# A change to a kernel

A Trainium2 kernel in Tile. Each change is traced through the code before it is run; then its result is given, and at the end why.

## The inputs

From the reference program:

~~~python
D_MODEL = 1024
BATCH = 1
SEQ = 512
DEPTH = 1
N_MEM = 256
Q_BLOCK = 128
RMS_EPS = 1e-6
NEG_INF = -1e30
ROPE_THETA = 10000.0
POS_OFFSET_MAX = 1024
DIFF_HEADS = 8
DIFF_HALF_DIM = 32
DIFF_V_DIM = 2 * DIFF_HALF_DIM
DIFF_QK_WIDTH = DIFF_HEADS * 2 * DIFF_HALF_DIM
DIFF_WIDTH = DIFF_HEADS * DIFF_V_DIM
MLA_HEADS = 8
MLA_Q_RANK = 256
MLA_KV_RANK = 128
MLA_NOPE_DIM = 64
MLA_ROPE_DIM = 32
MLA_QK_DIM = MLA_NOPE_DIM + MLA_ROPE_DIM
MLA_V_DIM = 64
MLA_WIDTH = MLA_HEADS * MLA_V_DIM
MIX_WIDTH = DIFF_WIDTH + MLA_WIDTH
IN_SPLITS = (DIFF_QK_WIDTH,
             2 * DIFF_QK_WIDTH,
             2 * DIFF_QK_WIDTH + DIFF_WIDTH,
             2 * DIFF_QK_WIDTH + DIFF_WIDTH + MLA_Q_RANK,
             2 * DIFF_QK_WIDTH + DIFF_WIDTH + MLA_Q_RANK + MLA_KV_RANK)
IN_PROJ_WIDTH = IN_SPLITS[-1] + MLA_ROPE_DIM
MEM_HEADS = 4
MEM_HEAD_DIM = 128
MEM_WIDTH = MEM_HEADS * MEM_HEAD_DIM
N_GROUPS = 4
EXPERTS_PER_GROUP = 8
N_EXPERTS = N_GROUPS * EXPERTS_PER_GROUP
def setup_inputs(seed=0):
    out = dict(first_inputs(seed))
    for name, value in second_inputs(seed + 1).items():
        if name != "x":
            out[name + "_2"] = value
    return out
def setup_inputs(seed=0):
    import zlib
    import numpy as np
    out = dict(_drawn_inputs(seed))
    spreads = {}
    factors = {'diff_lambda_q2': 3.245,
     'diff_lambda_k2': 7.009,
     'norm_cross_g': 8.0,
     'norm_mem_g': 5.101,
     'b_group_router': 5.846,
     'b_expert_router': 3.158,
     'ln_mix_2': 3.029,
     'ln_ffn_2': 2.937,
     'ln_mem_2': 8.0,
     'gdn_norm_2': 5.245,
     'swa_sinks_2': 35.524,
     'ln_kv_2': 8.0}
    for name, (base, spread) in spreads.items():
        noise = np.random.default_rng([zlib.crc32(name.encode()), seed]).standard_normal(out[name].shape)
        drawn = base * np.exp(spread * noise) if base else spread * noise
        out[name] = jnp.asarray(drawn.astype(out[name].dtype))
    for name, factor in factors.items():
        out[name] = (out[name] * factor).astype(out[name].dtype)
    return out
~~~

## The kernel

This version passes the check below. Parts that the changes do not touch are left out, as marked.

~~~python
from contextlib import ExitStack
import numpy as np
import concourse.bass as bass
import concourse.tile as tile
# ... lines 5 to 10 stand in the diff
AX = mybir.AxisListType.X
PSUM = bass.MemoryType.PSUM
P = 128
# ... lines 14 to 19 stand in the diff
HI=0
HS=0
GPOS=2
GG="z0:g2:4"
NB1=0
XE="-"
MSEQ="v0 p1 h0 r0 v1 h1 p2 h2 c0 h3 c1 p3 h4 h5 k1 k0 n0 m0 h6 m1 h7 m2"
PQ=(0,4)
NB0=3
QP=6
BKBG=3
BKG=3
BA=2
BBT=3
BQGT=3
BVB=2
BSZ=2
BPAD=3
GL=5
XTRA=0
RB=8
EB=4
FB=4
SB3=7
PB=3
GSEQ="a0 z0 i0 v0 a1 s0 a2 i1 i2 v1 z1 s1 a3 v2 z2 s2 i3 a4 v3 z3 s3 i4 v4 a5 z4 s4 v5 i5 z5 m0 m1 s5 t0"
SB=2
LAG=2
QB=3
SEQ="m0 m1 q0 k t0 t1 a0 q1 t2 a1 q2 a2 q3 t3 a3 q4 a4 q5 a5"
NW=3
NH=3
MH=2
EPS = 1e-6
def _kc(w):
    k, n = w.shape
    return w.reshape(k // P, P, n).transpose(1, 0, 2)
def _units(w, ncol):
    a = _kc(w)
    n = w.shape[1] // ncol
# ... lines 60 to 65 left out
class Cols:
    def __init__(self):
        self.parts, self.off, self.n = [], {}, 0
    def add(self, name, a):
        a = np.asarray(a)
        if a.ndim == 1:
            a = a[:, None]
        assert a.shape[0] == P, (name, a.shape)
        self.off[name] = (self.n, a.shape[1])
        self.parts.append(a.astype(np.float32, copy=False))
        self.n += a.shape[1]
    def get(self):
        return np.ascontiguousarray(np.concatenate(self.parts, 1))
def _inv_freq(theta, dim):
    e = -np.arange(0, dim, 2, dtype=np.float32) / np.float32(dim)
# ... lines 81 to 85 left out
def constants():
# ... lines 87 to 89 left out
    c.add("ident", np.eye(P))
# ... lines 91 to 114 left out
    c.add("half", np.stack([r < 64, r >= 64], 1))
# ... lines 116 to 119 left out
    c.add("last", np.broadcast_to((r == P - 1)[:, None], (P, P)))
# ... lines 121 to 128 left out
        same = (r[:, None] // (2 * s)) == (r[None, :] // (2 * s))
# ... lines 130 to 143 left out
def pack(inp):
# ... lines 145 to 154 left out
    sm = smalls(g)
# ... lines 156 to 178 left out
    gu = np.concatenate([wg, wu], 2).reshape(16, 2, 4, 2, P, 512).transpose(0, 2, 4, 1, 3, 5)
# ... lines 180 to 191 left out
    for l in range(2):
# ... lines 193 to 199 left out
        gu = g["w_gate_up_2"][l]
        o[f"w_gu{l}"] = _units(np.concatenate(
            [gu.reshape(D, 2, 22, P).transpose(0, 2, 1, 3).reshape(D, 5632)], 1), P)
        dn = g["w_down_2"][l].reshape(2, 11, P, 8, P).transpose(0, 3, 2, 1, 4)
        o[f"w_dn{l}"] = np.ascontiguousarray(dn.reshape(16, P, 11 * P))
    w = g["swa_w_q_2"][0]
    qs = w[:, :768].reshape(D, 12, 64)
    o["w_swa"] = _units(np.concatenate([qs[:, order].reshape(D, 768), w[:, 768:]], 1), P)
# ... lines 208 to 212 left out
def smalls(g):
# ... lines 214 to 222 left out
    for l in range(2):
        s.add(f"ln_mix_2{l}", _fm(g["ln_mix_2"][l]))
        s.add(f"ln_ffn_2{l}", _fm(g["ln_ffn_2"][l]))
# ... lines 226 to 231 left out
class K:
    def __init__(self, tc, d, sm_off, phases=None, dbg=None):
        self.tc, self.nc, self.d = tc, tc.nc, d
        self.sm_off = sm_off
# ... lines 236 to 242 left out
    def on(self, ph):
        return self.phases is None or ph in self.phases
# ... lines 245 to 247 left out
    def cst(self, name, lo=0, hi=None):
        ph, o, n = self.cst_off[name]
        hi = n if hi is None else hi
        return self.cst_t[ph][:, o + lo:o + hi]
    def cst_load(self, pool, ph):
        src = self.d["cst_" + ph]
        self.cst_t[ph] = pool.tile([P, src.shape[1]], F32, name="cst_" + ph)
        self.nc.sync.dma_start(self.cst_t[ph], src)
    def sm(self, name, lo=0, hi=None):
        o, n = self.sm_off[name]
        hi = n if hi is None else hi
        return self.sm_t[:, o + lo:o + hi]
    def room(self, st, *, raw, parts):
        old = getattr(self, "rings", {k: [] for k in ("raw", "hi", "lo")})
        new = {}
        for k in old:
            n = raw if k == "raw" else parts
            p = [st.enter_context(self.tc.tile_pool(name=f"w{k}{len(old[k])}", bufs=n))] if n else []
            new[k] = old[k] + p * n
        self.rings, self.turn = new, {k: 0 for k in new}
        def back():
            self.rings, self.turn = old, {k: 0 for k in old}
        st.callback(back)
    def all_raw(self, st):
        old = self.rings
        r = [old[k] for k in ("raw", "hi", "lo")]
        self.rings = {"raw": sum(r, [])}
        self.turn = {"raw": 0}
        def back():
            self.rings, self.turn = old, {k: 0 for k in old}
        st.callback(back)
# ... lines 279 to 286 left out
    def ahead(self):
        if self.pre and len(self.pend) < NPRE // 2:
            old = self.rings, self.turn
            self.rings, self.turn = {"raw": [self.pre] * NPRE}, {"raw": 0}
            with self.tc.issue_after(self.last_load):
                self.pend.append(self.fetch(self.order.pop(0), 2)[0])
            self.rings, self.turn = old
    def piece(self, kind, dt):
        r = self.rings[kind]
        self.turn[kind] += 1
        return r[(self.turn[kind] - 1) % len(r)].tile([P, 1024], dt, name=kind, tag="w")
    def fetch(self, ap, kper):
        n = ap.shape[-1] // kper
        per = min(kper, 1024 // n)
        if kper % per and kper // per == 1:
            per = -(-kper // 2)
        tiles = []
        for c in range(0, kper, per):
            f = (min(c + per, kper) - c) * n
            t = self.piece("raw", F32)[:, :f]
            self.last_load = self.nc.sync.dma_start(t, ap[:, c * n:c * n + f]).ins
            tiles.append(t)
        return tiles, n, per
    def parts(self, raw):
        tiles, n, per = raw
        out = []
        for t in tiles:
            f = t.shape[1]
            hi, lo = (self.piece(k, F32R)[:, :f] for k in ("hi", "lo"))
            self.split(hi, lo, t, eng=self.lo_eng)
            out.append((hi, lo))
        def at(c, a, b):
            o = (c % per) * n
            return [t[:, o + a:o + b] for t in out[c // per]]
        return at
    def load(self, src, i, kper):
        return self.parts(self.early.pop(0) if self.early else self.fetch(src[i], kper))
    def mm3(self, ps, a, b, first, last):
        mm = self.nc.tensor.matmul
        mm(ps, a[0], b[0], start=first, stop=False)
        mm(ps, a[0], b[1], start=False, stop=False)
        mm(ps, a[1], b[0], start=False, stop=last)
    def split(self, hi, lo, src, scale=None, eng=None):
        nc = self.nc
        if scale is None:
            nc.scalar.activation(hi, src, AF.Copy)
            (eng or nc.vector).tensor_tensor(lo, src, hi.bitcast(F32), OP.subtract)
# ... lines 334 to 339 stand in the diff
        t = self.tiny.tile([P, 32], F32, name="rp", tag=tag)
        nc.vector.tensor_scalar(t[:, :n], sums, scale, EPS, op0=OP.mult, op1=OP.add)
        nc.gpsimd.tensor_tensor(out, t[:, :n], self.mhalf[:, :n], OP.pow)
    def stats(self, chunks, dim, tmp, ntok=T, bank=None, both=False):
        nc = self.nc
        acc = None
        for i, c in enumerate(chunks):
            s = tmp("sqt")[:, :ntok]
            if both and i % 2:
                nc.vector.tensor_tensor(s, c, c, OP.mult)
            else:
                nc.scalar.activation(s, c, AF.Square)
            if acc is None:
# ... lines 353 to 358 stand in the diff
            m = nc.tensor.matmul(ps[:, t:t + 1], acc[:, t * P:(t + 1) * P], self.ones[:, 0:1], start=True, stop=True)
        self.gates = [m.ins]
        rt = self.stat.tile([P, 4], F32, name="rt", tag="rt")[:, :nt]
        self.rpow(rt, ps[:, :nt], 1.0 / dim)
        pb = ps if bank else self.pmm.tile([P, T], F32, name="stb", tag="mm")
        bc = self.stat.tile([P, T], F32, name="rbc", tag="rbc")[:, :ntok]
        self.rows_of(bc, rt, pb)
        return rt, bc
    def rows_of(self, bc, rt, ps):
        nt = rt.shape[1]
        for t in range(nt):
            m = self.nc.tensor.matmul(ps[:, t * P:(t + 1) * P], rt[:, t:t + 1].to_broadcast([P, P]), self.cst("ident"),
                                      start=True, stop=True)
        self.gates.append(m.ins)
        self.rows_done = self.nc.vector.tensor_copy(bc, ps[:, :nt * P]).ins
    def two_norms(self, g1, g2, bank, pool):
        nc = self.nc
        V = nc.vector
        gg = pool.tile([P, 8, 3], F32, name="gg")
        V.tensor_tensor(gg[:, :, 0], self.sm(g1), self.sm(g2), OP.mult)
        V.tensor_tensor(gg[:, :, 1], self.sm(g1), self.sm(g1), OP.mult)
        V.memset(gg[:, :, 2], 1.0)
        hs = self.norm_split(lambda c: gg[:, c, 0:1], [int(k) for k in XE if k != "-"])
        sums = [bank.tile([P, T], F32, name=f"sum{t}", tag=f"sum{t}") for t in range(4)]
        for c in range(8):
            s = self.sq.tile([P, T], F32, name="sqt", tag="sq")
            nc.scalar.activation(s, self.x[c], AF.Square)
            for t in range(4):
                m = nc.tensor.matmul(sums[t][:, 0:2], s[:, t * P:(t + 1) * P], gg[:, c, 1:3], start=c == 0, stop=c == 7)
        r1, rt = pool.tile([P, 4], F32, name="r1"), self.stat.tile([P, 4], F32, name="rt", tag="rt")
        u = self.tiny.tile([P, 32], F32, name="rp", tag="rp")
        for t in range(4):
            V.tensor_scalar(u[:, t:t + 1], sums[t][:, 1:2], 1.0 / D, EPS, op0=OP.mult, op1=OP.add)
        nc.gpsimd.tensor_tensor(r1, u[:, 0:4], self.mhalf[:, 0:4], OP.pow)
        for t in range(4):
            V.scalar_tensor_tensor(u[:, 4 + t:5 + t], sums[t][:, 0:1], 1.0, r1[:, t:t + 1], op0=OP.mult, op1=OP.mult)
        V.tensor_tensor(u[:, 4:8], u[:, 4:8], r1, OP.mult)
        self.rpow(rt, u[:, 4:8], 1.0 / D)
        V.tensor_tensor(rt, rt, r1, OP.mult)
        rbc = self.stat.tile([P, T], F32, name="rbc", tag="rbc")
        rows = lambda: bank.tile([P, T], F32, name="stp", tag="mm")
        self.gates, self.nblk = [m.ins], NB1
        self.rows_of(rbc, rt, rows())
        r1bc = pool.tile([P, T], F32, name="r1bc")
        self.rows_of(r1bc, r1, rows())
        return hs, rt, rbc, r1bc
    def norm_split(self, gname, pool=()):
        gain = gname if callable(gname) else lambda c: self.sm(gname, c, c + 1)
        hs = []
        for c in range(8):
            if c % 4 == 0:
                hi, lo = self.half()
            self.split(hi[:, c % 4], lo[:, c % 4], self.x[c], gain(c), self.nc.gpsimd if c in pool else None)
            hs.append((hi[:, c % 4], lo[:, c % 4]))
        return hs
    def start(self, gname, both=False):
        hs = self.norm_split(gname)
        with self.tc.tile_pool(name="pst", bufs=1, space=PSUM) as q:
            r = (hs,) + self.xstats(q, both)
        self.nblk = 0
        return r
    def xstats(self, bank=None, both=False):
        return self.stats(self.x, D, lambda n: self.sq.tile([P, T], F32, name=n, tag="sq"), bank=bank, both=both)
    def half(self):
        return (self.xs.tile([P, 4, T], F32R, name="xh", tag="xh"), self.xs.tile([P, 4, T], F32R, name="xl", tag="xl"))
    def blk(self, w, j, hs, n=T, gate=None, late=0, bank=None):
        ps = bank or self.pmm.tile([P, T], F32, name="mmp", tag="mm")
        kc = len(hs)
        self.nblk += 1
        for c in range(kc):
            with ExitStack() as st:
                if gate and c >= late:
                    st.enter_context(self.tc.issue_after(gate))
                if self.nblk == 2:
                    st.enter_context(self.tc.issue_after(self.gates[c * 2 // kc]))
                self.mm3(ps[:, :n], w(c, j * P, (j + 1) * P), hs[c], c == 0, c == kc - 1)
        return ps[:, :n]
    def proj(self, src, j, hs, n=T, bank=None, gate=None, late=0):
        return self.blk(self.load(src, j, len(hs)), 0, hs, n, bank=bank, gate=gate, late=late)
    def few(self, w, hs, pool):
        nc = self.nc
        raw = self.fetch(w[0], 8)[0][0].rearrange("p (k n) -> p k n", k=8)
        st = self.piece("hi", F32R).rearrange("p (k n) -> p k n", k=8)
        self.split(st[:, :, 0:64], st[:, :, 64:128], raw)
        ps = self.pmm.tile([P, T], F32, name="mmp", tag="mm")
        for c in range(8):
            for k in range(2):
                nc.tensor.matmul(ps, st[:, c], hs[c][k], start=c + k == 0, stop=c == 7 and k == 1)
        o = pool.tile([P, T], F32, name="fewo", tag="fewo")
        nc.scalar.activation(o, ps, AF.Copy)
        pt = self.pmm.tile([P, T], F32, name="mmp", tag="mm")
        for t in range(4):
            nc.tensor.matmul(pt[:, t * 64:(t + 1) * 64], o[:, t * P:(t + 1) * P], self.cst("i2"), start=True, stop=True)
        return pt[:, 0:256].rearrange("p (a b) -> p a b", a=4)
    def out_proj(self, src, hs):
        for c in range(8):
            ps = self.proj(src, c, hs)
            self.nc.vector.tensor_tensor(self.x[c], ps, self.x[c], OP.add)
    def build(self):
        tc, nc, d = self.tc, self.nc, self.d
        with ExitStack() as st:
            e = lambda **k: st.enter_context(tc.tile_pool(**k))
            self.cp = e(name="const", bufs=1)
            self.stat = e(name="stat", bufs=2)
            self.tiny = e(name="tiny", bufs=3)
            self.xp = e(name="xp", bufs=8)
            self.xs = e(name="xs", bufs=3)
            self.room(st, raw=NW, parts=NH)
            self.sq = e(name="sq", bufs=3)
            self.pmm = e(name="pmm", bufs=2, space=PSUM)
# ... lines 469 to 476 left out
            nc.scalar.activation(cp.tile([P, 32], F32, name="warm"), self.mhalf, AF.Square)
            self.sm_t = cp.tile([P, d["sm"].shape[1]], F32, name="smt")
            nc.sync.dma_start(self.sm_t, d["sm"])
            for c in range(8):
                t = self.xp.tile([P, T], F32, name="x", tag="x")
                nc.sync.dma_start(t, d["xT"][:, c])
                self.x.append(t)
                if self.on("mix") and c in (0, 3):
                    self.early.append(self.fetch(d["w_qk"][0 if c == 0 else 4], 8))
            self.cst_load(cp, "all")
            dp = e(name="kvd", bufs=1, space=bass.MemoryType.DRAM)
# ... lines 488 to 519 left out
    def last_norm(self, gname):
        nc = self.nc
        tmp = lambda n: self.sq.tile([P, T], F32, name=n, tag="sq")
        gain = lambda c: self.sm(gname, c, c + 1)
        out = [t.rearrange("p a (b t) -> p (a b) t", b=2).bitcast(F32) for t in self.half()]
        acc = tmp("acc")
# ... lines 526 to 532 left out
        def write(half, bc):
            o, ts = out[half], slice(half * 256, half * 256 + 256)
            for c in range(8):
                if c in (1, 3):
                    nc.gpsimd.tensor_tensor(o[:, c], self.x[c][:, ts], bc, OP.mult)
                else:
                    nc.vector.scalar_tensor_tensor(o[:, c], self.x[c][:, ts], gain(c), bc, op0=OP.mult, op1=OP.mult)
                if c % 2:
                    (nc.sync if c % 4 > 1 else nc.scalar).dma_start(self.d["out"][:, c - 1:c + 1, ts], o[:, c - 1:c + 1])
        with self.tc.tile_pool(name="pst", bufs=2, space=PSUM) as q:
            for t0 in (0, 256):
                ts = slice(t0, t0 + 256)
                a = acc[:, ts]
                for c in (6, 7):
                    s = tmp("sqt")[:, ts]
                    nc.vector.tensor_tensor(s, self.x[c][:, ts], self.x[c][:, ts], OP.mult)
                    nc.vector.tensor_tensor(a, a, s, OP.add)
                ps = q.tile([P, T], F32, name="stp", tag="mm")
                for t in range(2):
                    m = nc.tensor.matmul(ps[:, t:t + 1], a[:, t * P:(t + 1) * P], self.ones[:, 0:1], start=True, stop=True)
                rt = self.stat.tile([P, 4], F32, name="rt", tag="rt")[:, 0:2]
                self.rpow(rt, ps[:, 0:2], 1.0 / D)
                bc = self.stat.tile([P, T], F32, name="rbc", tag="rbc")[:, 0:256]
                self.rows_of(bc, rt, ps[:, 256:512])
                if t0 == 0:
                    write(0, bc)
                    yield m.ins
                else:
                    write(1, bc)
    def mem_load(self, src, gname):
        nc = self.nc
        raw = [t[:, i * 256:i * 256 + 256] for t in self.fetch(src.rearrange("p a b -> p (a b)"), 8)[0] for i in range(4)]
        hi, lo = self.half()
        hi = hi.rearrange("p a (b t) -> p (a b) t", b=2)
        lo = lo.rearrange("p a (b t) -> p (a b) t", b=2)
        hs = []
        for c in range(8):
            self.split(hi[:, c], lo[:, c], raw[c], self.sm(gname, c, c + 1))
            hs.append((hi[:, c], lo[:, c]))
        rt, bc = self.stats(raw, D,
                            lambda n: self.sq.tile([P, T], F32, name=n, tag="sq"), ntok=256)
        return hs, rt, bc
    def mem_keys(self, m, wk, n, dst):
        nc = self.nc
        hs, rt, bc = m
        for j in range(0, n // P, 2):
            t = self.sq.tile([P, T], F32, name="mk", tag="sq")
            for i in range(2):
                ps = self.proj(wk, j + i, hs, 256)
                nc.vector.tensor_tensor(t[:, i * 256:i * 256 + 256], ps, bc, OP.mult)
            nc.sync.dma_start(dst[0][:, j * 256:j * 256 + 512], t)
    def mem_values(self, m, wv, n, dst):
        hs, rt, bc = m
        out = [self.sq.tile([P, T], F32, name="mv", tag="sq")[:, :n] for t in range(2)]
        for u in range(n // 256):
            self.tok_proj(out, wv, hs, rt, u)
        for t in range(2):
            self.nc.sync.dma_start(dst[1][:, t * n:t * n + n], out[t])
    def mem_kv(self, src, pool, n):
        t = pool.tile([P, 2, 2 * n], F32, name="memkv")
        for k in range(2):
            self.nc.sync.dma_start(t[:, k], src[k])
        return t[:, 0].rearrange("p (a b) -> p a b", b=256), t[:, 1].rearrange("p (a b) -> p a b", b=n)
    def mem_attn(self, q, kv, dh, mh, ml, wk, ps_s, ps_t, ps_o, part=range(4)):
# ... lines 597 to 599 left out
        for t in part:
            ts = slice(t * P, (t + 1) * P)
            po = ps_o.tile([P, 512], F32, name="po", tag="po")
            for pr in range(2):
                hh = (2 * pr, 2 * pr + 1) if dh == P else (pr, pr + 2)
                ps = ps_s.tile([P, 512], F32, name="sc", tag="sc").rearrange("p (a b) -> p a b", a=2)
                mn = self.tiny.tile([P, 4], F32, name="mn", tag="mn")
                sm = self.tiny.tile([P, 4], F32, name="sm", tag="sm")
                ex = wk.tile([P, 2, 256], F32, name="mex", tag="mex")
# ... lines 609 to 611 left out
                nc.vector.tensor_reduce(mn[:, 0:2], ps, AX, OP.min)
                for a in range(2):
                    nc.scalar.activation(ex[:, a], ps[:, a], AF.Exp, bias=mn[:, a:a + 1], scale=-1.0,
                                         accum_out=sm[:, a:a + 1])
                nc.vector.reciprocal(sm[:, 2:4], sm[:, 0:2])
                for a in range(2):
                    nc.vector.tensor_scalar(ex[:, a], ex[:, a], sm[:, 2 + a:3 + a], None, op0=OP.mult)
                pt = ps_t.tile([P, 512], F32, name="pt", tag="pt")
                for a in range(2):
                    for k in range(2):
                        i = 2 * a + k
                        nc.tensor.transpose(pt[:, i * P:(i + 1) * P], ex[:, a, k * P:(k + 1) * P], self.cst("ident"))
                pT = wk.tile([P, 512], F32, name="pT", tag="pT")
                nc.scalar.activation(pT, pt, AF.Copy)
# ... lines 626 to 629 left out
                        i = 2 * a + k
                        nc.tensor.matmul(po[r0:r0 + dh, c * P:(c + 1) * P], vt[:, k, h * dh:(h + 1) * dh],
                                         pT[:, i * P:(i + 1) * P], start=k == 0, stop=k == 1)
            self.split(mh[:, :, ts], ml[:, :, ts], po[:, :nch * P].rearrange("p (c t) -> p c t", c=nch))
    def cross(self):
        tc, nc, d = self.tc, self.nc, self.d
        with ExitStack() as st:
            e = lambda **k: st.enter_context(tc.tile_pool(**k))
            self.room(st, raw=1, parts=1)
            mp = e(name="crp", bufs=1)
            wk = e(name="crw", bufs=2)
            ps_s = e(name="ps_s", bufs=2, space=PSUM)
            ps_t = e(name="ps_t", bufs=2, space=PSUM)
            ps_o = e(name="ps_o", bufs=1, space=PSUM)
            if self.phases and not self.on("mix"):
                m = self.mem_load(d["memT"], "norm_mem_g")
                self.mem_keys(m, d["w_mem_k"], 512, self.kv1d)
                self.mem_values(m, d["w_mem_v"], 512, self.kv1d)
            kv = self.mem_kv(self.kv1d, mp, 512)
            hs, rt, bc = self.start("norm_cross_g")
            q = []
            for j in range(4):
                ps = self.proj(d["w_mem_q"], j, hs)
                self.ahead()
                t = mp.tile([P, T], F32, name=f"mq{j}")
                nc.vector.scalar_tensor_tensor(t, ps, -(128.0 ** -0.5), bc, op0=OP.mult, op1=OP.mult)
                q.append(t)
            mh, ml = self.half()
            self.mem_attn(q, kv, 128, mh, ml, wk, ps_s, ps_t, ps_o)
            hs = [(mh[:, c], ml[:, c]) for c in range(4)]
            for u in range(4):
                w = self.load(d["w_mem_o"], u, 4)
                self.ahead()
                for j in range(2):
                    ps = self.blk(w, j, hs)
                    c = 2 * u + j
# ... lines 666 to 704 stand in the diff
                        for k in range(2):
                            add(w[k], last[k], t, 256, gate, 0 if k else GL)
                        gate = next(end, None)
    def mem_kv2(self):
        d = self.d
        m = self.mem_load(d["mem2T"], "ln_mem_2")
        for l in range(2):
            self.mem_keys(m, d[f"w_mem_k2{l}"], 256, self.kv2d[l])
            self.mem_values(m, d[f"w_mem_v2{l}"], 256, self.kv2d[l])
    def gdn(self):
        tc, nc, d = self.tc, self.nc, self.d
        with ExitStack() as st:
            e = lambda **k: st.enter_context(tc.tile_pool(**k))
            gp = e(name="gdp", bufs=1)
            dp = e(name="gdx", bufs=1, space=bass.MemoryType.DRAM)
            xd = dp.tile([8, P, T], F32, name="xd")
            with tc.tile_pool(name="pst", bufs=1, space=PSUM) as q:
                hs, rt, rbc, r1bc = self.two_norms("norm_final_g", "ln_mix_20", q, gp)
            for c in range(8):
                nc.sync.dma_start(xd[c], self.x[c])
            wk = e(name="gdw", bufs=2)
            p1 = e(name="gp1", bufs=2, space=PSUM)
            p2 = e(name="gp2", bufs=1, space=PSUM)
            p3 = e(name="gp3", bufs=1, space=PSUM)
            bank1 = lambda name: p1.tile([P, 512], F32, name=name, tag="g1")
            v3 = lambda t: t.rearrange("p (a b) -> p a b", a=4)
            F = lambda name, bufs=2: wk.tile([P, 512], F32, name=name, tag=name, bufs=bufs)
            R = lambda name: self.xp.tile([P, 512], F32, name=name, tag="x")
            I = self.cst("ident")
            self.cst_load(gp, "gdn")
            kv2 = self.mem_kv(self.kv2d[0], gp, 256)
            two = lambda ap: ap.unsqueeze(1).to_broadcast([P, 2, P])
            rows = gp.tile([P, 12], F32, name="rows2")
            nc.scalar.dma_start(rows, d["rows2"][:, 0:12].to_broadcast([P, 12]))
            pba = self.few(d["w_gdn_ba"], hs, gp)
            G = lambda name: gp.tile([P, 4, 6], F32, name=name)
# ... lines 741 to 746 left out
            nc.vector.tensor_tensor(ba, pba[:, :, 0:12], rt.unsqueeze(2).to_broadcast([P, 4, 12]), OP.mult)
            mark = {}
            genes = {g.split(":")[0]: g.split(":")[1:] for g in GG.split()}
            def gate_of(k, h):
                g = genes.get(f"{k}{h}")
                return dict(gate=mark[g[0]], late=int(g[1])) if g and g[0] in mark else {}
            def gates():
                nc.vector.tensor_scalar(beta, ba[:, :, 0:6], -80.0, None, op0=OP.max)
                nc.scalar.activation(beta, beta, AF.Exp, scale=-1.0)
# ... lines 756 to 758 left out
                nc.vector.tensor_scalar(hgain, self.sm("gdn_norm_2"), 0.5, None, op0=OP.mult)
                xx = G("xx")
                nc.vector.tensor_tensor(xx, ba[:, :, 6:12], rows[:, 0:6].unsqueeze(1).to_broadcast([P, 4, 6]), OP.add)
                u, s, s2, g = G("uu"), G("ss"), G("s2"), G("gg")
                nc.scalar.activation(u, xx, AF.Abs)
                nc.scalar.activation(u, u, AF.Exp, scale=-1.0)
# ... lines 765 to 777 left out
                nc.vector.scalar_tensor_tensor(g, g, -1.0, ea.unsqueeze(1).to_broadcast([P, 4, 6]), op0=OP.mult, op1=OP.mult)
                ps = bank1("gc")
                m1 = nc.tensor.matmul(ps[:, 0:24], self.cst("triu"), g.rearrange("p a b -> p (a b)"), start=True, stop=True)
                nc.vector.tensor_copy(f2(gc), ps[:, 0:24])
                m2 = nc.tensor.matmul(ps[:, 32:56], self.cst("last"), f2(gc), start=True, stop=True)
                nc.scalar.activation(f2(egl), ps[:, 32:56], AF.Exp)
                nc.vector.tensor_tensor(f2(kgs), ps[:, 32:56], f2(gc), OP.subtract)
# ... lines 785 to 788 left out
                at = [part[:, :, k].rearrange("p h t -> p t h") for k in range(3)]
                nc.vector.tensor_copy(at[0], gc)
                nc.vector.tensor_tensor(rest, gc, at[0].bitcast(F32), OP.subtract)
                nc.vector.tensor_copy(at[1], rest)
                nc.vector.tensor_tensor(at[2], rest, at[1].bitcast(F32), OP.subtract)
# ... lines 794 to 799 left out
                nc.vector.tensor_copy(head3, self.cst("head3")[0:18])
            def bcol(ap):
                return ap.unsqueeze(2).to_broadcast([P, 4, P])
            def conv(ps, blk):
                pad = wk.tile([P, T + 4], F32, name="pad", tag="pad", bufs=BPAD)
# ... lines 805 to 807 left out
                o = self.sm("conv", blk * 4, blk * 4 + 4)
                nc.scalar.activation(y, pad[:, 4:], AF.Copy, scale=o[:, 3:4])
# ... lines 810 to 812 left out
            def silu2(y, t):
                nc.scalar.activation(t, y, AF.Tanh, scale=0.5)
                nc.vector.scalar_tensor_tensor(y, t, 1.0, y, op0=OP.add, op1=OP.mult)
                return y
            def tposes(src, bank):
                pt = bank("tp")
                for t in range(4):
                    nc.tensor.transpose(pt[:, t * P:(t + 1) * P], src[:, t * P:(t + 1) * P], I)
                return pt
            def quads(bank, name, lhs, rhs):
                pq = bank(name)
# ... lines 824 to 827 left out
            def prepare(h):
                w = lambda j: self.proj(d["w_gdn"], 4 * h + j, hs, **gate_of("qk"[j], h))
                small = lambda name, n=4: wk.tile([P, n], F32, name=name, tag=name, bufs=3)
# ... lines 831 to 835 left out
                sq = R("ysq")
# ... lines 837 to 860 left out
                pb = bank1("pb")
# ... lines 862 to 869 left out
                pg = quads(bank1, "pg", kT, kT)
# ... lines 871 to 877 left out
                pg = quads(bank1, "pg", kT, qT)
                BT = F("BT", BBT)
# ... lines 880 to 888 left out
            def gate(h):
# ... lines 890 to 893 left out
            def invert(h, A, Dg):
                room = lambda name, n, bufs=1: wk.tile([P, n], F32, name=name, tag=f"{name}{h % 2}", bufs=bufs)
                bank = lambda name: p2.tile([P, 512], F32, name=name, tag=f"g2{h % 2}")
# ... lines 897 to 904 left out
                X = wk.tile([P, 256], F32, name="X", tag="X", bufs=1)
# ... lines 906 to 931 left out
                inv = T0
                for lv in range(3, 7):
# ... lines 934 to 940 left out
                    split = lambda t: t.rearrange("p (g two s) -> p g two s", two=2, s=s)
# ... lines 942 to 951 left out
                    if lv < 6:
                        inv = tposes(U, bank)
# ... lines 954 to 958 left out
            def solve(h, U, kbg, vb):
# ... lines 960 to 965 left out
                pu = p2.tile([P, 512], F32, name="pu", tag=f"g2{h % 2}")
# ... lines 967 to 971 left out
            def scan(h, wT, uu, kg, qgT, BT, eq, sz, mh, ml):
                S = None
                sm = lambda name: wk.tile([P, P], F32, name=name, tag=name)
                for n in range(4):
                    ts = slice(n * P, (n + 1) * P)
                    pa = p3.tile([P, 512], F32, name="pa", tag="pa")
                    pb = p3.tile([P, 512], F32, name="pb", tag="pb")
# ... lines 979 to 998 left out
                    sq, on, fm = sm("osq"), sm("on"), sm("fm")
# ... lines 1000 to 1015 left out
                def tile(self, shape, dt, name, tag):
                    return bank1(name)
            class Ring:
                def tile(self, shape, dt, name, tag):
                    t = R(name)
                    return t if len(shape) == 2 else t.rearrange("p (a b) -> p a b", a=shape[1])
            class BankO:
                def tile(self, shape, dt, name, tag):
                    return self_.pmm.tile([P, 512], F32, name=name, tag="mm")
# ... lines 1025 to 1032 left out
            tail.append(gp.tile([P, T], F32R, name="mixt"))
# ... lines 1034 to 1036 left out
            for w in GSEQ.split():
# ... lines 1038 to 1045 left out
                if k == "s":
                    _, kbg, kg, qgT, BT, _, eq, _ = hd[h]
# ... lines 1048 to 1060 left out
    def swa_tables(self, pool):
        nc = self.nc
        B = lambda name, dt=F32: self.sq.tile([P, T], dt, name=name, tag="sq")
# ... lines 1064 to 1075 left out
    def swa(self):
        tc, nc, d = self.tc, self.nc, self.d
        V = nc.vector
        hs, rt, rbc = self.start("ln_mix_21")
        with ExitStack() as st:
            e = lambda **k: st.enter_context(tc.tile_pool(**k))
            gp = e(name="swp", bufs=1)
            rp = e(name="swr", bufs=RB)
# ... lines 1084 to 1088 left out
            R = lambda name, dt=F32: rp.tile([P, 512], dt, name=name, tag="r")
# ... lines 1090 to 1124 left out
            def attend(c, q):
                po = ps_o.tile([P, 512], F32, name="po", tag="po")
                mn = self.tiny.tile([P, 2, 4], F32, name="mns", tag="mns")
                sm = self.tiny.tile([P, 2, 4], F32, name="sms", tag="sms")
                sk = self.tiny.tile([P, 2, 4], F32, name="sks", tag="sks")
                for n0 in range(0, 4, 2):
                    pTs = []
                    for a in range(2):
# ... lines 1133 to 1137 left out
                        pt = ps_t.tile([P, 512], F32, name="pt", tag="pt").rearrange("p (a b) -> p a b", a=2)
                        both = slice(n0, n0 + 2)
                        w = [(min(n, 1) + 1) * P for n in (n0, n0 + 1)]
                        for i in range(2):
# ... lines 1142 to 1146 left out
                            nc.scalar.activation(ex[:, i, :nk], ex[:, i, :nk], AF.Exp, bias=mn[:, a, n:n + 1], scale=-1.0,
                                                 accum_out=sm[:, a, n:n + 1])
# ... lines 1149 to 1171 left out
            def late():
                if tail:
                    c, po = tail.pop()
                    hi, lo, i = mix[c]
# ... lines 1176 to 1184 left out
                def tile(self, shape, dt, name, tag):
                    t = R(name)
                    return t if len(shape) == 2 else t.rearrange("p (a b) -> p a b", a=shape[1])
# ... lines 1188 to 1199 left out
    def moe(self):
        tc, nc, d = self.tc, self.nc, self.d
        with ExitStack() as st:
# ... lines 1203 to 1214 left out
            with ExitStack() as s2:
# ... lines 1216 to 1220 left out
                rt, rbc = self.xstats()
# ... lines 1222 to 1235 left out
                def bc(ap, n):
# ... lines 1237 to 1318 left out
            last = len(self.rings["raw"])
# ... lines 1320 to 1336 left out
            def gather(q):
# ... lines 1338 to 1343 left out
                for c in range(0, 8, 2):
                    pgt = self.pmm.tile([P, 512], F32, name="pgt", tag="mm")
# ... lines 1346 to 1365 left out
            def gate_up(p, xg, ms):
# ... lines 1367 to 1373 left out
                sg = sw.tile([P, 256], F32, name="sg", tag="sg")
# ... lines 1375 to 1378 left out
            def down(p, sg):
                ph = p_h.tile([P, 2, P], F32, name="ph", tag="ph")
                for k in range(2):
                    nc.tensor.transpose(ph[:, k], sg[:, k * P:(k + 1) * P], I)
                act = sw.tile([P, 2, P], F32, name="act", tag="act")
                nc.scalar.activation(act, ph, AF.Copy)
                py = p_y.tile([P, 1024], F32, name="py", tag="py")
                for k in range(2):
                    w = weights()
                    for hf in range(2):
                        both(py[:, 512 * hf:512 * hf + 512], act[:, k], w, 512 * hf, k == 0, k == 1)
                return py
# ... lines 1391 to 1399 left out
            sg = gate_up(0, *g)
            for q in range(8):
# ... lines 1402 to 1408 left out
                for a in range(2):
# ... lines 1410 to 1413 left out
                    if p < 15:
                        sg = gate_up(p + 1, *g)
# ... lines 1416 to 1418 left out
    def overflow(self, flag, posm, wt, hs, rbc):
# ... lines 1420 to 1422 left out
        with tc.If(mx >= 64), ExitStack() as st:
# ... lines 1424 to 1435 left out
                nc.tensor.transpose(pw[0:32, t * P:(t + 1) * P], wo[:, t], self.cst("ident"))
# ... lines 1437 to 1440 left out
            with tc.For_i(0, 16, 1) as pi:
              for b in range(2):
                nc.sync.dma_start(wb, wdp[bass.ds(pi, 1), b].to_broadcast([P, T]))
                pr = [p4.tile([P, 512], F32, name=f"ovp{i}", tag=f"ovp{i}") for i in range(4)]
                for u in range(4):
                    gu = wp.tile([P, 2, 512], F32, name="ovg", tag="ovg")
# ... lines 1447 to 1452 left out
                dn = wp.tile([P, 2, 1024], F32, name="ovd", tag="ovd")
# ... lines 1454 to 1493 left out
    def mix(self):
        tc, nc, d = self.tc, self.nc, self.d
        V = nc.vector
        I = self.cst("ident")
        hs, rt, rbc = self.start("norm_mix_g", both=True)
        self.nblk = NB0
        with ExitStack() as st:
# ... lines 1501 to 1507 left out
            wk = e(name="mixw", bufs=2)
# ... lines 1509 to 1515 left out
            B = lambda name: self.sq.tile([P, T], F32, name=name, tag="sq")
            Y = lambda name, n: self.tiny.tile([P, n], F32, name=name, tag=name)
# ... lines 1518 to 1525 left out
            D = lambda name: qp.tile([P, 2, T], F32R, name=name, tag="qk")
            def pair(c):
                dr = dp.tile([2, 4, 96, T], F32R, name="qkd", tag="qkd")
                for x, slots in ((0, (0, 0, 1)), (1, (0, 1, 0))):
                    t = qk(c + 4 * x)
                    two = [self.sq.tile([P, T], F32R, name="qks", tag="sq") for k in range(2)]
# ... lines 1532 to 1548 left out
            late = st.enter_context(ExitStack())
# ... lines 1550 to 1596 left out
            def latent_norms():
                _, bq = self.stats(cq, 256, B)
# ... lines 1599 to 1608 left out
            def attend(h):
                c, a = divmod(h, 2)
                if a == 0:
                    ons[c] = wk.tile([P, 4, P], F32, name="on", tag="on", bufs=1)
# ... lines 1613 to 1616 left out
                mn, sm = Y("mnd", 8), Y("smd", 8)
                for i in range(4):
# ... lines 1619 to 1629 left out
                    for m in range(2):
                        nc.scalar.activation(es[m], es[m], AF.Exp, bias=mi[:, m:m + 1], scale=-slope,
                                             accum_out=sm[:, 4 * m + i:4 * m + i + 1])
# ... lines 1633 to 1637 left out
                sq = wk.tile([P, 256], F32, name="osq", tag="osq", bufs=1)
# ... lines 1639 to 1647 left out
                    pt = ps_t.tile([P, 512], F32, name="pt", tag="pt")
# ... lines 1649 to 1700 left out
            for c in range(4):
                qk = [nxt, heads(2 * c + 1)]
                po = ps_o.tile([P, 512], F32, name="po", tag="po")
                mn, sm = Y("mnm", 8), Y("smm", 8)
# ... lines 1705 to 1734 left out
            _, bc = self.stats(oa, 512, B)
# ... lines 1736 to 1750 left out
        pt = ps_t.tile([P, 512], F32, name="pt", tag="pt")
        for k in range(nk):
            nc.tensor.transpose(pt[:, k * P:(k + 1) * P], p[:, k * P:(k + 1) * P], self.cst("ident"))
# ... lines 1754 to 1779 left out
~~~

## The check

Each version is built for the chip and then run in the instruction-level simulator with its race detector on. The run must end, and the outputs must be finite and agree with the reference within bounds. A version can fail by a data race, a semaphore race, a deadlock, NaN or inf, wrong values, a read of memory that it has not written, or a refusal by the build. The simulator fills memory that was never written with NaN and refuses most reads of bytes that still belong to an earlier tile. Tile gives a tile its slot at its first write; tiles of one tag take their slots in the order in which the code first writes them, while other ready work may be reordered; a deadlock over slots is found when the kernel is built.

## Change 1, to the kernel above

~~~diff
--- before.py
+++ after.py
@@ -5,6 +5,8 @@
 from concourse import mybir
 F32 = mybir.dt.float32
 F32R = mybir.dt.float32r
+F16 = mybir.dt.float16
+BF16 = mybir.dt.bfloat16
 I32 = mybir.dt.int32
 AF = mybir.ActivationFunctionType
 OP = mybir.AluOpType
@@ -14,6 +16,9 @@
 T = 512
 D = 1024
 BIG = 1e30
+MAGIC = float(0x5f3759df + (15 << 23))
+EXPO = 0x7f800000
+AHEAD = 2
 PEND=6
 NPRE=8
 MP=0
@@ -334,6 +339,131 @@
         else:
             nc.scalar.activation(hi, src, AF.Copy, scale=scale)
             (eng or nc.vector).scalar_tensor_tensor(lo, src, scale, hi.bitcast(F32), op0=OP.mult, op1=OP.subtract)
+    def fp16_room(self, st):
+        old = self.rings
+        r = [old[k] for k in ("raw", "hi", "lo")]
+        r = sum(r, [])
+        n = -(-len(r) * 5 // 9)
+        self.rings, self.turn = {"raw": r[:n], "h16": r[n:]}, {"raw": 0, "h16": 0}
+        self.mt = st.enter_context(self.tc.tile_pool(name="mt", bufs=2))
+        self.pmag = st.enter_context(self.tc.tile_pool(name="pmag", bufs=2, space=PSUM))
+        def back():
+            self.rings, self.turn = old, {k: 0 for k in old}
+        st.callback(back)
+    def squares(self, out, src, junk=None):
+        junk = self.junk[:, :src.shape[-1]] if junk is None else junk
+        with self.nc.allow_low_precision(reason="a bound's power of two"):
+            self.nc.scalar.activation(junk, src, AF.Square, accum_out=out)
+    def pow2(self, sums, groups, inv_of=None, late=None):
+        nc, V = self.nc, self.nc.vector
+        n = len(groups)
+        ps = self.pmag.tile([P, 8], F32, name="mag", tag="mag")[:, :n]
+        for j, (a, b) in enumerate(groups):
+            for k in range(a, b):
+                nc.tensor.matmul(ps[:, j:j + 1], self.ones16, sums[:, k:k + 1], start=k == a, stop=k == b - 1)
+        s = self.mt.tile([P, 8], I32, name="mags", tag="mags", bufs=8)
+        V.tensor_scalar(s[:, :n], ps.bitcast(I32), 1, None, op0=OP.logical_shift_right)
+        V.tensor_scalar(s[:, :n], s[:, :n], -1.0, MAGIC, op0=OP.mult, op1=OP.add)
+        V.tensor_scalar(s[:, :n], s[:, :n], EXPO, None, op0=OP.bitwise_and)
+        V.tensor_scalar(s[:, 4:4 + n], s[:, :n], -1.0, float(254 << 23) if inv_of is None else inv_of,
+                        op0=OP.mult, op1=OP.add)
+        return s[:, :n].bitcast(F32), s[:, 4:4 + n].bitcast(F32)
+    def split16(self, hi, lo, src, scale):
+        nc = self.nc
+        nc.scalar.activation(hi, src, AF.Copy, scale=scale)
+        nc.vector.scalar_tensor_tensor(lo, src, scale, hi, op0=OP.mult, op1=OP.subtract)
+    def plan(self, pieces, xk):
+        self.todo, self.ready, self.xk = list(pieces), [], xk
+    def prep(self):
+        group = self.todo.pop(0)
+        raws = [self.fetch(ap, kper) for ap, kper in group]
+        n = sum(len(r[0]) for r in raws)
+        sums = self.mt.tile([P, 4], BF16, name="wsum", tag="wsum", bufs=8)
+        k, groups = 0, []
+        for tiles, _, _ in raws:
+            for i, t in enumerate(tiles):
+                self.squares(sums[:, k + i:k + i + 1], t)
+            groups.append((k, k + len(tiles)))
+            k += len(tiles)
+        s, inv = self.pow2(sums, groups, self.xk)
+        for j, r in enumerate(raws):
+            self.ready.append((r, s[:, j:j + 1], inv[:, j:j + 1]))
+    def next16(self):
+        while self.todo and len(self.ready) < AHEAD + 1:
+            self.prep()
+        (tiles, n, per), s, inv = self.ready.pop(0)
+        out = []
+        for t in tiles:
+            f = t.shape[1]
+            r = self.rings["h16"]
+            self.turn["h16"] += 1
+            b = r[(self.turn["h16"] - 1) % len(r)].tile([P, 2, 1024], F16, name="h16", tag="w")
+            hi, lo = b[:, 0, :f], b[:, 1, :f]
+            self.split16(hi, lo, t, s)
+            out.append((hi, lo))
+        def at(c, a, b):
+            o = (c % per) * n
+            return [t[:, o + a:o + b] for t in out[c // per]]
+        return at, inv
+    def start16(self, gname):
+        nc, V = self.nc, self.nc.vector
+        sums = self.mt.tile([P, 9], F32, name="xsum", tag="xsum", bufs=1)
+        s16 = self.mt.tile([P, 1], BF16, name="xsum16", tag="xsum16", bufs=1)
+        acc = None
+        for c in range(8):
+            t = self.sq.tile([P, T], F32, name="sqt", tag="sq")
+            nc.scalar.activation(t, self.x[c], AF.Square, accum_out=sums[:, c:c + 1])
+            if acc is None:
+                acc = t
+            else:
+                (V if c == 7 else nc.gpsimd).tensor_tensor(acc, acc, t, OP.add)
+        with nc.allow_low_precision(reason="a bound's power of two"):
+            V.tensor_reduce(s16, sums[:, 0:8], AX, OP.add)
+        s, inv = self.pow2(s16, [(0, 1)])
+        o, _ = self.gain_off[gname]
+        sg = self.mt.tile([P, 8], F32, name="sg16", tag="sg16", bufs=2)
+        V.tensor_scalar(sg, self.gnorm[:, o:o + 8], s, None, op0=OP.mult)
+        hs = []
+        for c in range(8):
+            if c % 4 == 0:
+                hi, lo = self.half16()
+            self.split16(hi[:, c % 4], lo[:, c % 4], self.x[c], sg[:, c:c + 1])
+            hs.append((hi[:, c % 4], lo[:, c % 4]))
+        xk = self.mt.tile([P, 1], F32, name="xk", tag="xk", bufs=2)
+        V.tensor_tensor(inv, inv, self.ginv[:, self.gains.index(gname):self.gains.index(gname) + 1], OP.mult)
+        V.tensor_scalar(xk, inv.bitcast(I32), float(127 << 23), None, op0=OP.add)
+        with self.tc.tile_pool(name="pst", bufs=1, space=PSUM) as q:
+            rt, bc = self.norm_of(acc, T, D, q)
+        return hs, rt, bc, xk
+    def half16(self):
+        return (self.xs.tile([P, 4, T], F16, name="xh16", tag="xh"), self.xs.tile([P, 4, T], F16, name="xl16", tag="xl"))
+    def gain_scales(self, pool, names):
+        nc, V = self.nc, self.nc.vector
+        self.gains, n = names, len(names)
+        self.gain_off = {}
+        tot = sum(self.sm_off[g][1] for g in names)
+        self.gnorm = pool.tile([P, tot], F32, name="gnorm")
+        self.ginv = pool.tile([P, n], F32, name="ginv")
+        m = self.tiny.tile([P, 32], F32, name="rp", tag="rp")
+        for i, g in enumerate(names):
+            V.tensor_reduce(m[:, i:i + 1], self.sm(g), AX, OP.max, apply_absolute_value=True)
+        r = pool.tile([P, n], I32, name="grec")
+        with self.tc.tile_pool(name="pgs", bufs=1, space=PSUM) as q:
+            pt = q.tile([P, T], F32, name="pgt", tag="a")
+            nc.tensor.transpose(pt[:n, 0:P], m[:, 0:n], self.cst("ident"))
+            mm = pool.tile([n, 1], F32, name="gmax")
+            V.tensor_reduce(mm, pt[:n, 0:P], AX, OP.max)
+            pb = q.tile([P, T], F32, name="pgb", tag="b")
+            nc.tensor.matmul(pb[:, 0:n], mm.to_broadcast([n, P]), self.cst("ident")[:n, :n], start=True, stop=True)
+            V.tensor_scalar(self.ginv, pb[:, 0:n], 1e-30, None, op0=OP.max)
+        V.tensor_scalar(self.ginv.bitcast(I32), self.ginv.bitcast(I32), EXPO, None, op0=OP.bitwise_and)
+        V.tensor_scalar(r, self.ginv.bitcast(I32), -1.0, float(254 << 23), op0=OP.mult, op1=OP.add)
+        o = 0
+        for i, g in enumerate(names):
+            k = self.sm_off[g][1]
+            V.tensor_scalar(self.gnorm[:, o:o + k], self.sm(g), r[:, i:i + 1].bitcast(F32), None, op0=OP.mult)
+            self.gain_off[g] = (o, k)
+            o += k
     def rpow(self, out, sums, scale, tag="rp"):
         nc = self.nc
         n = sums.shape[1]
@@ -353,6 +483,9 @@
                 acc = s
             else:
                 (nc.vector if i == len(chunks) - 1 else nc.gpsimd).tensor_tensor(acc, acc, s, OP.add)
+        return self.norm_of(acc, ntok, dim, bank)
+    def norm_of(self, acc, ntok, dim, bank=None):
+        nc = self.nc
         nt = ntok // P
         ps = (bank or self.pmm).tile([P, T], F32, name="stp", tag="mm")
         for t in range(nt):
@@ -666,39 +799,59 @@
                     nc.vector.tensor_tensor(self.x[c], ps, self.x[c], OP.add)
     def ffn(self, l, mid=None, end=None):
         tc, nc, d = self.tc, self.nc, self.d
-        hs, rt, bc = self.start(f"ln_ffn_2{l}")
+        V = nc.vector
         with ExitStack() as st:
             e = lambda **k: st.enter_context(tc.tile_pool(**k))
-            ah = e(name="ah", bufs=13)
-            al = e(name="al", bufs=13)
-            wk = e(name="fw", bufs=2)
             if end:
                 self.room(st, raw=0, parts=1)
+            self.fp16_room(st)
+            fc = e(name="fc", bufs=1)
+            self.ones16 = fc.tile([P, P], BF16, name="ones16")
+            nc.gpsimd.memset(self.ones16, 1.0)
+            self.junk = fc.tile([P, 1024], BF16, name="junk")
+            self.gain_scales(fc, [f"ln_ffn_2{l}"])
+            hs, rt, bc, xk = self.start16(f"ln_ffn_2{l}")
+            ap = e(name="fa", bufs=12)
+            ah = e(name="ah", bufs=12)
+            wk = e(name="fw", bufs=2)
+            gu, dn = d[f"w_gu{l}"], d[f"w_dn{l}"]
             for half in range(2):
                 if half and mid:
                     mid()
+                self.plan([[(gu[2 * (half * 11 + j) + k], 8) for k in range(2)] for j in range(11)], xk)
                 act = []
+                sums = self.mt.tile([P, 11], F32, name="asum", tag="asum", bufs=2)
                 for j in range(11):
-                    pg = self.proj(d[f"w_gu{l}"], 2 * (half * 11 + j), hs)
-                    pu = self.proj(d[f"w_gu{l}"], 2 * (half * 11 + j) + 1, hs)
+                    w, ig = self.next16()
+                    pg = self.blk(w, 0, hs)
+                    w, iu = self.next16()
+                    pu = self.blk(w, 0, hs)
                     g = wk.tile([P, T], F32, name="g", tag="g")
-                    nc.vector.tensor_tensor(g, pg, bc, OP.mult)
+                    V.scalar_tensor_tensor(g, pg, ig, bc, op0=OP.mult, op1=OP.mult)
                     nc.scalar.activation(g, g, AF.Silu)
                     nc.gpsimd.tensor_tensor(g, g, bc, OP.mult)
-                    a = wk.tile([P, T], F32, name="a", tag="a")
-                    nc.vector.tensor_tensor(a, pu, g, OP.mult)
-                    hi = ah.tile([P, T], F32R, name="ahi", tag="ahi")
-                    lo = al.tile([P, T], F32R, name="alo", tag="alo")
-                    self.split(hi, lo, a)
-                    act.append((hi, lo))
-                down = lambda c: self.load(d[f"w_dn{l}"], half * 8 + c, 11)
+                    a = ap.tile([P, T], F32, name="a", tag="a")
+                    V.scalar_tensor_tensor(a, pu, iu, g, op0=OP.mult, op1=OP.mult)
+                    self.squares(sums[:, j:j + 1], a)
+                    act.append(a)
+                s16 = self.mt.tile([P, 1], BF16, name="asum16", tag="asum16", bufs=2)
+                with nc.allow_low_precision(reason="a bound's power of two"):
+                    V.tensor_reduce(s16, sums, AX, OP.add)
+                sa, ia = self.pow2(s16, [(0, 1)])
+                ak = self.mt.tile([P, 1], F32, name="ak", tag="ak", bufs=2)
+                V.tensor_scalar(ak, ia.bitcast(I32), float(127 << 23), None, op0=OP.add)
+                for j in range(11):
+                    t = ah.tile([P, 2, T], F16, name="ahl", tag="ahl")
+                    self.split16(t[:, 0], t[:, 1], act[j], sa)
+                    act[j] = (t[:, 0], t[:, 1])
+                self.plan([[(dn[half * 8 + c], 11)] for c in range(8)], ak)
                 def add(w, c, t=0, n=T, gate=None, late=0):
-                    ps = self.blk(w, 0, [[p[:, t:t + n] for p in a] for a in act], n, gate, late)
-                    nc.vector.tensor_tensor(self.x[c][:, t:t + n], ps, self.x[c][:, t:t + n], OP.add)
+                    ps = self.blk(w[0], 0, [[p[:, t:t + n] for p in a] for a in act], n, gate, late)
+                    V.scalar_tensor_tensor(self.x[c][:, t:t + n], ps, w[1], self.x[c][:, t:t + n], op0=OP.mult, op1=OP.add)
                 last = (6, 7) if half and end else ()
                 for c in range(8 - len(last)):
-                    add(down(c), c)
-                w = [down(c) for c in last]
+                    add(self.next16(), c)
+                w = [self.next16() for c in last]
                 if last:
                     gate = None
                     for t in (0, 256):
~~~

### Trace

1. Hunks in order.
 - Dtypes F16 and BF16 are added, with constants MAGIC, EXPO and AHEAD=2.
 - New helpers: `fp16_room` re-deals the weight pools into "raw" and "h16" and opens `mt` and the PSUM pool `pmag` (2 banks). `pow2`, `split16`, `plan`/`prep`/`next16`, `start16` and `gain_scales` are also new.
 - `stats` is cut in two, with `norm_of` as its tail.
 - `ffn` uses fp16 hi/lo pairs. Pools `fa` (12) and `ah` (12) replace `ah`/`al` (13 each). Weights go through `next16`, and the inverse scales go into the vector ops.

2. `pow2` arithmetic. Each column gets one complete group with `start=k == a`, one after another, so a cleared bit harms no open group. The shifted int32 is negated and added to MAGIC in fp32. The rounding error near 1.6e9 is about a hundred units, far below one exponent step of 8388608, and `bitwise_and` with EXPO keeps only the exponent. The result is a power of two near 2^15/norm, so scaled entries stay near or below 2^15, inside fp16. `float(254 << 23)` minus exponent bits is exact, because all terms are multiples of 2^23. That gives 1/s.

3. `xk`. It holds the integer bits of inv plus 127<<23, stored as an fp32 number. The sum is a multiple of 2^23, so it is exact. In `prep`, `-s + xk` gives exponent 127+a-b, the product of the two inverses. Columns 4:4+n with n at most 2 fit the 8-wide tile. The gain factor is multiplied into inv before `xk` is taken, and `gnorm` carries its reciprocal. Values agree.

4. New reads. `self.ones16` and `self.junk` are allocated before `start16`, and ones16 is set by memset. `sums` columns 0..7 are written by `accum_out`, and the reduce reads only `sums[:, 0:8]` of the 9. `asum` has 11 columns and all 11 are written. In `gain_scales`, `m[:, 0:n]` is written for n=1 and `ginv` is written before its in-place mask. No unwritten byte is read.

5. Operands. GpSimd touches only SBUF: the memset, the squares' sum, and g times bc. DVE ops take one PSUM tensor each (`pg` with bc, `pu` with g). No narrow write goes to PSUM, which the Trainium skill's PSUM page would make unsafe. A two-scalar op mixes an immediate with an fp32 `[P,1]`. Legal by what is printed.

6. Space. The old pools took 13·2·2 KiB + 4·2 KiB = 60 KiB. The new ones take 24 + 24 + 4 KiB, junk 2 KiB and small tiles, about 55 KiB. PSUM holds pmm 2, pmag 2 and at most 2 temporary banks. An h16 tile of `[P, 2, 1024]` F16 is 4096 bytes, equal to a raw tile. Growth is no problem.

7. Which pools do the rings hold? `room` does `new[k] = old[k] + p * n`, one pool with n bufs listed n times. With NW=3 and NH=3 the concatenation is W,W,W,H,H,H,L,L,L. No wrapping room around the call without `end` is printed. Lines 488 to 519 are left out, so 9 is taken from the printed lines. n = ceil(45/9) = 5. Then raw = W W W H H and h16 = H L L L. Pool H (3 slots, tag "w") therefore serves both streams. Can the two together need four slots?

8. Gate/up. `kper`=8, n=128 gives per=8, one tile per unit. The first `next16` preps two groups, raws 0..3. Call 4 preps raws 6,7, so 4..7 are live. Raw k is in H for k mod 5 in {3,4}; h16 k is in H for k mod 4 = 0.
 - k=4: H holds raw 4 and h16 4, two slots.
 - k=8: raws 8..11 are live; H holds 8, 9 and h16 8, three slots.
 - k=12: 13, 14 and h16 12, three slots.
 - k=20: todo is exhausted, so no more arrive.
 This part fits.

9. Down, half 0. `kper`=11: per = min(11, 8) = 8, 11%8 is nonzero and 11//8 == 1, so per=6 and each unit is two tiles (768 and 640 columns). `while self.todo and len(self.ready) < AHEAD + 1` counts units, so three units put six raws in flight over a ring of five. Turns start at 22 for both rings. Raw 22+k is in H when (2+k)%5 is 3 or 4: k = 1, 2, 6, 7. h16 22+k is in H when (2+k)%4 is 0: k = 2, 6.

10. Is six over five alone fatal? Raws 0..5 land in W,H,H,W,W,W, so raw 5 lacks a W slot. But the split of raw 0 (W) writes h16 0 in L and needs nothing from raw 5. It is ready work, may be moved ahead, and frees W. That alone does not lock.

11. Next call, c=1. `ready` is 2, so `prep` fetches raws 6 and 7, both in H, before unit 1 (raws 2 and 3) is popped. Order of first writes in H: raw 1, raw 2, raw 6, raw 7, h16 2. Raw 1 is freed by its own split at c=0. Then H holds raw 2, raw 6 and raw 7, all three slots. h16 2 is what `split16(hi, lo, t, s)` writes from raw 2, so raw 2 cannot be released until h16 2 has a slot.

12. Can raw 6 or raw 7 leave H first? Raw 6's split writes h16 6, also in H, and that stands behind h16 2 in tag order. Raw 7's split writes h16 7 in L, after h16 3, 4 and 5 in that pool. h16 3 is released only by unit 1's matmuls. These run in one accumulation whose first matmul uses h16 2, so h16 3 stays. h16 4 and 5 belong to unit 2, whose `mmp` tile must be first written after unit 1's, and unit 1's waits for h16 2. With L's three slots held by 3, 4 and 5, h16 7 gets none. The cycle closes, with no alternative order.

13. Remaining place: the call with `end`. `room(raw=0, parts=1)` makes 11 entries, n=7, raw = W W W H H H H', h16 = L L L L'. The streams no longer share a pool and six raws fit seven, so this call is fine. The call without `end` is the one that locks. What `mid` runs is left out; if it called `piece("hi")`, that key would be missing, but nothing printed shows it.

14. Weighing. Arithmetic, operands and space close. The shared pool H needs four slots of three at the second down unit of the first half, on every schedule that keeps tag order. Only a larger hidden ring would avoid it. The forecast is a slot deadlock found at build.

Verdict before the run: it deadlocks (chance of passing: 24 in 100).

### Result

The version deadlocked.

~~~text
DeadlockException: Deadlock detected!
Tile h16_11379 (needed by I-11380, InstActivation from kernel.py::373) is waiting for a slot of tag 'w' of pool 'whi0' (bufs=3); all of that tag's slots are held by raw_11293, raw_11364, raw_11366.
Tile raw_11534 (needed by I-11535, InstDMACopy from kernel.py::312) is waiting for a slot of tag 'w' of pool 'wraw0' (bufs=3); all of that tag's slots are held by raw_11420, raw_11422, raw_11476.
Tile h16_11494 (needed by I-11495, InstActivation from kernel.py::373) is waiting for a slot of tag 'w' of pool 'wlo0' (bufs=3); all of that tag's slots are held by h16_11382, h16_11435, h16_11438.
If the tiles on a line above must be live at the same time, raise bufs= for their tag or give some of them another tag.
  line 1928, in kernel: with tile.TileContext(nc, schedule_with_timeline_sim=True) as tc:
~~~

## Trying a fix

Steps 7 and 11 to 12 found it. `whi0` is H: `raw_11293`, `raw_11364` and `raw_11366` are raws 2, 6 and 7, and `h16_11379` is h16 2. In `wlo0`, `h16_11494` waits as h16 7. In `wraw0`, `raw_11534` waits behind raws 8, 9 and 10. The cut in `fp16_room` must fall between pools.

~~~diff
--- before.py
+++ after.py
@@ -344,5 +344,5 @@
         r = [old[k] for k in ("raw", "hi", "lo")]
         r = sum(r, [])
-        n = -(-len(r) * 5 // 9)
+        n = len(old["raw"]) + len(old["hi"])
         self.rings, self.turn = {"raw": r[:n], "h16": r[n:]}, {"raw": 0, "h16": 0}
         self.mt = st.enter_context(self.tc.tile_pool(name="mt", bufs=2))
~~~

Raws now get W and H, six slots for at most six raws, and fp16 pairs get L alone. Three slots hold one down unit of two tiles plus one more, and each reuse waits only on earlier splits or matmuls. With `end` the cut stays at 7 and 4, and the two last units hold exactly four pairs. No space is added. The remaining risk is numerical values or a race that the deadlock hid. Chance of passing: 82 in 100.

The patched version passed the check.

The run confirms that whole pools per stream close the cycle; it did not go on a chip. The patch cures the fault and keeps the fp16 change and `AHEAD = 2`, giving up one h16 slot, four down to three, and so some split-ahead room. With `end` the cut is unchanged. "must fall between pools" is too strong: `AHEAD = 1` would fetch raws 6 and 7 only after raw 2 is split.

## Why change 1 failed

A tile takes its slot at its first write, and tiles of one tag are first written in code order, by the check's description. A source must therefore not wait in a pool whose slots later sources can fill, with none of them able to leave first, before its own split writes there. Before the change raw, hi and lo each had pools of their own, and `load` fetched one unit and split it at once. The patch restores that separation: a raw slot waits only for earlier splits, an h16 slot only for earlier matmuls.

On a chip. The build stops while the instructions are being ordered, so no program exists and nothing reaches a chip.

The trace in hindsight. Steps 11 and 12 decided it, and the message's three H holders and three L holders fit them. The 71 between `raw_11293` and `raw_11364`, against 56 between `raw_11364` and `raw_11420`, likely fits raws 2 and 6 of the first half; raws 4 and 8 of the second would lie two such periods apart.

Step 8 holds when its calls are counted from zero, as its k is: four units are ready at call 0, call 2 preps raws 4 and 5, and call 4 preps 6 and 7, so raws 4..7 are live there.

Step 7 took nine ring entries with lines left out; the pool names and `bufs=3` fit it. Step 13's call with `end` and what `mid` runs rested on left-out lines; the pass shows that neither stops the patched version, whose cut with `end` is still 7 and 4.

To carry over. When prefetched sources and their splits go through shared rings, count prefetch in tiles, expand the ring lists into real pools, and check, turn offset included, that a prefetched source cannot take the slot that the split of an earlier source in that pool needs. Cutting a ring between pools, so that sources and their splits share none, rules this out.
